# A change to a kernel

A Trainium2 kernel in raw Bass. Each change is traced through the code before it is run; then its result is given, and at the end why.

## The inputs

From the reference program:

~~~python
D_MODEL = 1024
BATCH = 1
SEQ = 512
DEPTH = 1
GRID_W = 64
CTX_LEN = 256
D_FF = 2816
MACARON_WEIGHT = 0.5
S5_WIDTH = 512
S5_GROUP = 16
S5_GROUPS = S5_WIDTH // S5_GROUP
S5_STATE = 64
GLA_HEADS = 4
GLA_DK = 64
GLA_DV = 128
GLA_KEY = GLA_HEADS * GLA_DK
GLA_VAL = GLA_HEADS * GLA_DV
GLA_GATE_RANK = 16
GLA_GATE_NORM = 16.0
GLA_CHUNK = 64
N_DIR = 2
N_BRANCH = 2
N_MOD = 9
RMS_EPS = 1e-6
D_IN = S5_WIDTH + 2 * GLA_KEY + 2 * GLA_VAL + N_DIR * GLA_GATE_RANK + N_BRANCH * D_MODEL
kernel_name = 'hybrid_s5_gla_macaron_dit_layer'
f32 = jnp.float32
~~~

The reference program's inputs, by name, type and shape:

~~~text
x: float32 [1, 512, 1024]
c: float32 [1, 1024]
ctx: float32 [1, 256, 1024]
c_ctx: float32 [1024]
ada_w: float32 [1, 1024, 9216]
ada_b: float32 [1, 9216]
ffn1_norm: float32 [1, 1024]
ffn1_w_gate: float32 [1, 1024, 2816]
ffn1_w_up: float32 [1, 1024, 2816]
ffn1_w_down: float32 [1, 2816, 1024]
mix_norm: float32 [1, 1024]
w_in: float32 [1, 1024, 4128]
s5_lambda_re: float32 [1, 2, 32, 64]
s5_lambda_im: float32 [1, 2, 32, 64]
s5_log_dt: float32 [1, 2, 32]
s5_b_re: float32 [1, 2, 32, 64, 16]
s5_b_im: float32 [1, 2, 32, 64, 16]
s5_c_re: float32 [1, 2, 32, 16, 64]
s5_c_im: float32 [1, 2, 32, 16, 64]
s5_d: float32 [1, 512]
s5_glu_w: float32 [1, 512, 512]
s5_glu_b: float32 [1, 512]
s5_out: float32 [1, 512, 1024]
gla_gate_up: float32 [1, 2, 16, 256]
gla_gate_b: float32 [1, 2, 256]
gla_norm: float32 [1, 512]
gla_out: float32 [1, 512, 1024]
w_o: float32 [1, 1024, 1024]
ffn2_norm: float32 [1, 1024]
ffn2_w_gate: float32 [1, 1024, 2816]
ffn2_w_up: float32 [1, 1024, 2816]
ffn2_w_down: float32 [1, 2816, 1024]
final_norm: float32 [1024]
~~~

## The kernel

This version passes the check below. Parts that the changes do not touch are left out, as marked.

~~~python
from contextlib import ExitStack
import math
import numpy as np
import concourse.bass as bass
from concourse import mybir
F32 = mybir.dt.float32
F32R = mybir.dt.float32r
I32 = mybir.dt.int32
ALU = mybir.AluOpType
ACT = mybir.ActivationFunctionType
AX = mybir.AxisListType
P = 128
D = 1024
KD = D // P
FF = 2816
NL, NC = 512, 256
NT = NL + NC
EPS = 1e-6
G, GC, SP5 = 32, 16, 64
W5 = G * GC
NDIR = 2
DG = NDIR * G
# ... lines 23 to 55 left out
        self.reps, self.tiles, self.side, self.segs, self.units, self.jobs = reps, tiles, side, segs, units, jobs
# ... lines 57 to 61 left out
def _parts(spec):
    parts, segs, units, jobs = [], 0, 0, 0
    for reps, tiles, side, late in spec:
        p = Part(reps, tiles, side, late, segs, units, jobs)
        parts.append(p)
        segs, units, jobs = segs + reps, units + reps * p.useg, jobs + reps * p.jseg
# ... lines 68 to 80 left out
QUARTERS = 4
QW = D // QUARTERS
# ... lines 83 to 94 left out
ADA_RING = 2
# ... lines 96 to 116 left out
UNIT, JOB = {}, {}
def x_job(t):
    return JOB["x_first"] + t if t < 4 else JOB["x_rest"] + t - 4
def _number(table, parts):
    n = 0
    for name, count in parts:
        table[name] = n
        n += count
    table["end"] = n
# ... lines 126 to 134 left out
Y_BUFFERS = 6
MERGE_ORDER = [("y", 0), ("y", 1), ("mb", 0), ("y", 2), ("mb", 1), ("mb", 2), ("y", 3), ("mb", 3), ("yt", 0), ("mb", 4), ("yt", 1),
# ... lines 137 to 143 stand in the diff
              ("end", 0)])
NADA = 9 * KD
# ... lines 146 to 236 left out
def build(nc, a, out):
# ... lines 238 to 245 left out
    def place(name, shape, dt, at=None):
# ... lines 247 to 253 left out
    KB = 1024
# ... lines 255 to 259 left out
    h_at = top[0]
    h_hi = place("h_hi", [P, KD, NT], F32R)
# ... lines 262 to 266 left out
    vt = place("vt", [P, P], F32)
    mod = place("mod", [P, NADA, 2], F32)
    amul = place("amul", [P, 3, KD, 2], F32)
# ... lines 270 to 276 left out
    gn_in = place("gn_in", [4, P], F32)
# ... lines 278 to 283 left out
    scratch_at = top[0]
# ... lines 285 to 292 left out
    s5_at = top[0] - 2 * NT * 4
    ada_at = (nc.sbuf_usable_end - 4 * (ADA_RING + 2) * D) // 64 * 64
# ... lines 295 to 354 left out
    gate_b = place("gate_b", [P, KD, NL], F32, at=h_at)
    mb = place("mb", [P, KD, NL], F32, at=h_at + 16 * KB)
    yb_hi = place("yb_hi", [P, 4, NL], F32R, at=h_at + 32 * KB)
    yb_lo = place("yb_lo", [P, 4, NL], F32R, at=h_at + 40 * KB)
    gate_a = place("gate_a", [P, KD, NL], F32, at=scratch_at)
# ... lines 360 to 366 stand in the diff
    ada_row = place("ada_row", [P, 2, 2 * QW], F32, at=ada_at + 4 * ADA_RING * D)
    cs_wide = place("cs_wide", [P, KD, STRIP], F32, at=ada_at + 4 * ADA_RING * D + 4 * KB)
    def quarter_tile(g, q):
        return ada_q[q if q < 3 else 1][g]
    s5p = [s5_at]
# ... lines 372 to 389 left out
    s5t_at = s5p[0]
    bp = prep("bp", [P, 4, CH, GC])
    cp = prep("cp", [P, 2, 4, 9, GC])
# ... lines 393 to 399 stand in the diff
    st_at = s5_at + 2 * NT * 4
    tx_hi = place("tx_hi", [P, 2, HK, HT], F32R, at=st_at)
    tx_lo = place("tx_lo", [P, 2, HK, HT], F32R, at=st_at + 8 * KB)
    part_sb = place("part_sb", [P, 2, 3, HT], F32, at=st_at + 16 * KB)
    assert st_at + 22 * KB <= ada_at
    wsum = place("wsum", [P, 2, 2, HK * P], F32, at=ada_at)
# ... lines 406 to 420 left out
    def lat(j):
        return ps[:, 2 * (j % 4), :]
    def ctx_(j):
        return ps[:, 2 * (j % 4) + 1, :]
# ... lines 425 to 439 left out
    def lam_p(c):
        return ps[:, 2 * c + 1, :].rearrange("p (k g) -> p k g", g=DG)
# ... lines 442 to 452 stand in the diff
        return part.late and f == part.tiles - 1
# ... lines 454 to 491 left out
    with ExitStack() as es:
        def sem(name):
            return es.enter_context(nc.semaphore(name))
        job_done = sem("job_done")
        slot_read = [sem(f"slot_read{s}") for s in range(4)]
# ... lines 497 to 501 left out
        def gate_loaded(t):
            return 2 * 16 if t < QUARTERS else 16
        ada_here = [sem(f"ada_here{s}") for s in range(ADA_RING)]
# ... lines 505 to 510 stand in the diff
        consts = sem("consts")
        small_in = sem("small_in")
# ... lines 513 to 522 left out
        cols_ok = sem("cols_ok")
# ... lines 524 to 553 left out
        xn_ok = sem("xn_ok")
        h_hi_ok = sem("h_hi_ok")
        h_ok = sem("h_ok")
# ... lines 557 to 559 left out
        s5_act = sem("s5_act")
# ... lines 561 to 618 left out
        def wait_read(eng, j):
            if j >= 4:
                eng.wait_ge(slot_read[j % 4], j // 4)
        def was_read(eng, j):
            eng.wait_ge(slot_read[j % 4], j // 4 + 1)
        def is_done(eng, j):
            eng.wait_ge(job_done, j + 1)
# ... lines 626 to 643 left out
        SMALL = 6
# ... lines 645 to 650 left out
        def _(sp):
# ... lines 652 to 667 left out
            def first_unit(v):
                sp.dma_start(raw(v, KD, P), first_src[v % 2][:, :, P * (v // 2):P * (v // 2) + P]).then_inc(w_here[v], 16)
            ada_cols_src = a["ada_w"][0].rearrange("(k p) c -> p k c", p=P)
            def quarter(q):
                for g in (1, 0):
# ... lines 673 to 684 stand in the diff
                gs = bass.ds(i * 8, 8)
                for d in range(NDIR):
                    for q, name in enumerate(("s5_b_re", "s5_b_im")):
# ... lines 688 to 690 left out
                    for q, name in enumerate(("s5_c_re", "s5_c_im", "s5_c_re")):
                        sp.dma_start(c_in[:, d, q, :], a[name][0, d, gs].rearrange("g c p -> (g c) p"))\
                            .then_inc(s5_in, 16)
            def ffn(first, pre, parts, with_ada):
# ... lines 695 to 697 left out
                def seg(part, i):
# ... lines 699 to 704 left out
                    for v in range(2 * tiles):
                        if with_ada and part.segs + i == 0 and v < JOINT:
                            continue
                        s = (u0 + v) % 4
                        sp.wait_ge(w_split, n + (v + 1))
                        sp.dma_start(raw(s, KD, P), gu_src[v % 2][:, :, bass.ds(i * (SEG * P) + (f0 + v // 2) * P, P)])\
# ... lines 711 to 717 stand in the diff
                            for k in ((0,), (1,), (), (), (), (), (), (2, 3, 4))[v]:
                                ada_tile(ADA_MIX + 1, k)
                    for v in range(part.downs):
                        if part.segs + i == 0:
# ... lines 722 to 754 left out
            for d in range(2):
                for r in (RANK * d, RANK * (2 + d), RANK * (4 + d), RANK * (6 + d)):
                    sp.dma_start(gate_up[r:r + RANK, d, :], a["gla_gate_up"][0, d]).then_inc(small_in, 16)
# ... lines 758 to 760 left out
            sp.wait_ge(xn_ok, 2 * KD)
# ... lines 762 to 858 left out
        def _(pool):
            pool.sem_inc(w_split, 4)
# ... lines 861 to 888 left out
            def ffn(units, jobs, parts_, fresh):
                def seg(part, i):
                    js = Seg(jobs + part.jobs, part.tiles, part.side)
# ... lines 892 to 897 stand in the diff
                                user = JOB["wo_b"] + v
                            pool.wait_ge(job_done, i * part.jseg + (user + 1))
# ... lines 900 to 905 left out
            while n < UNIT["ffn2"]:
                if n == UNIT["k"]:
                    pool.wait_ge(h_ok, KD + 3)
# ... lines 909 to 935 left out
            for k in range(KD):
                was_read(pool, last_job("down", 1, k))
                pool.tensor_scalar(xg[:, k, HALF[1]], x[:, k, HALF[1]], vt[:, 96 + k:97 + k], None, ALU.mult).then_inc(xgb_ok, 1)
        @block.tensor
        def _(pe):
# ... lines 941 to 967 left out
            def turn_vecs():
                j = JOB["vec"]
# ... lines 970 to 972 left out
            def keep_busy(n):
                for _ in range(n):
# ... lines 975 to 998 stand in the diff
                pe.wait_ge(root_inv, 1)
# ... lines 1000 to 1008 stand in the diff
                transpose(lam_cols(1), lam_in[:, 1, :]).then_inc(job_done, 1)
            pe.wait_ge(consts, 11)
            for t in range(4):
                turn_x(t)
# ... lines 1013 to 1028 stand in the diff
                if v % 2 == 0:
                    if v == 0:
# ... lines 1031 to 1086 left out
            def spread(o, tiles, made):
# ... lines 1088 to 1135 left out
            def ffn(units, jobs, parts, n, norms, act_base):
                two = n == NT
                def seg(part, i):
# ... lines 1139 to 1145 left out
                    def joint_hi(v, k):
                        pe.wait_ge(h_hi_ok, KD * norms + k + 1)
# ... lines 1148 to 1152 left out
                    def joint_lo(v, k):
                        pe.wait_ge(h_ok, KD * norms + k + 1)
# ... lines 1155 to 1163 left out
                    def joint_step(vs, k):
                        for v in vs:
                            joint_hi(v, k)
                        for v in vs:
                            joint_lo(v, k)
                    if joint:
                        joint_start(0)
                        joint_start(1)
                        joint_step((0, 1), 0)
                        joint_step((0, 1), 1)
                        row_products(1, 1)
                        row_products(1, 0)
                        joint_start(2)
# ... lines 1177 to 1196 stand in the diff
                            if v == 0:
                                first_jobs(un, js.jobs)
# ... lines 1199 to 1202 left out
                        nth = part.segs + i
# ... lines 1204 to 1275 left out
                    def act_here(k):
                        pe.wait_ge(act_lo_ok, i * SEG + (act_base + part.segs * SEG + k + 1))
# ... lines 1278 to 1354 left out
            for k in range(KD):
                pe.wait_ge(h_hi_ok, KD + k + 1)
# ... lines 1357 to 1366 left out
                pe.wait_ge(h_ok, KD + k + 1)
# ... lines 1368 to 1717 left out
        def _(act):
            own = [0]
            def link(ins):
                own[0] += 1
                ins.then_inc(act_own, 1)
                act.wait_ge(act_own, own[0])
# ... lines 1724 to 1730 left out
                act.dma_start(vecs[r0:r0 + n, :], src.rearrange("(r p) -> r p", p=P)).then_inc(vec_in, 16)
                r0 += n
# ... lines 1733 to 1738 stand in the diff
                row_squares(t)
            act.wait_ge(ms_ok, 6)
            act.activation(root[:, :], root[:, :], ACT.Sqrt, bias=eps[:, :], scale=1.0 / D).then_inc(root_ok, 1)
            j = JOB["vec"]
            is_done(act, j)
            act.activation(vt[:, :], lat(j)[:, 0:P], ACT.Copy).then_inc(slot_read[j % 4], 2)
            was_read(act, j)
            for v, row in enumerate((104, 112)):
                ins = act.activation(cs_wide[:, :, v], vt[:, row:row + 8], ACT.Silu)
            ins.then_inc(silu_c, 1)
# ... lines 1749 to 1778 stand in the diff
                    cv = ctx_(j).rearrange("p (d q c) -> p d q c", d=NDIR, q=2)
                    for o, q, sg in ((cm, 0, nsgn), (cms, 1, sgn)):
                        act.activation(o[:, :, :, :].rearrange("p d g c -> p d (g c)"), cv[:, :, q, :], ACT.Copy,
                                       scale=sg[:, 0:1])
                act.activation(bt_sb[:, :, :].rearrange("p g c -> p (g c)"), lat(j), ACT.Copy)\
# ... lines 1784 to 1804 left out
            def fold_copies(g):
# ... lines 1806 to 1811 left out
                act.activation(fold_sb[64:P, 0:w], other[0:64, 0:w], ACT.Copy).then_inc(fold_copied, 1)
# ... lines 1813 to 1819 left out
            def ffn(jobs, parts, n, act_base, blocks_of_h=None, tile_hi=None):
                def seg(part, i):
                    js = Seg(jobs + part.jobs, part.tiles, part.side)
                    g = ADA_START + part.segs + i
                    for f in range(part.tiles):
# ... lines 1825 to 1843 left out
                        if by_banks(part, f):
                            act.wait_ge(gu_half_ok, 1)
                            act.activation(*(t[:, 0, :] for t in (dst, src)), ACT.Copy).then_inc(act_half_ok, 1)
                            dst, src = (t[:, 1, :] for t in (dst, src))
                        act.wait_ge(gu_ok, i * SEG + (act_base + part.segs * SEG + f + 1))
# ... lines 1849 to 1856 stand in the diff
                                .then_inc(k_out, 16)
                    if n == NT and ADA_START < g < ADA_MIX:
# ... lines 1859 to 1862 left out
                    for i in range(part.reps):
                        seg(part, i)
# ... lines 1865 to 1872 stand in the diff
                was_read(act, JOB["norm1"] - 2 * KD + k)
                if k >= 2:
# ... lines 1875 to 1878 left out
            act.activation(root[:, 0:4], rows_lat(), ACT.Sqrt, bias=eps[:, :], scale=1.0 / D).then_inc(root_lat, 1)
# ... lines 1880 to 1884 left out
            act.wait_ge(cols_ok, 2)
            ctx_square(0)
            ctx_square(1)
            for k in range(KD):
                act.wait_ge(xn_ok, KD + k + 1)
                act.activation(h_hi[:, k, 0:NL], gu[:, k % 2, 0:NL], ACT.Identity, bias=mod[:, 24 + k, 0:1])\
                    .then_inc(h_hi_ok, 1)
# ... lines 1892 to 1896 left out
            act.activation(root[:, 4:6], rows_ctx(), ACT.Sqrt, bias=eps[:, :], scale=1.0 / D).then_inc(root_ctx, 1)
# ... lines 1898 to 1919 left out
            act.activation(glr[64:P, P:384], ctx_(j)[0:64, 0:NC], ACT.Copy).then_inc(slot_read[j % 4], 1)
            for q in range(2):
                evac_tokens(JOB["k"] + q, kt[:, q, :], NT, P)
            def softplus(p):
# ... lines 1924 to 1927 left out
                act.activation(g[:, :].rearrange("p (b c) -> p b c", b=2), both(GJ["z", p], 384), ACT.Abs,
                               bias=vt[:, 124 + 2 * (p % 2) + p // 2:125 + 2 * (p % 2) + p // 2]).then_inc(z_abs, 1)
                act.wait_ge(z_abs, p + 1)
                link(act.activation(g[:, :], g[:, :], ACT.Exp, scale=-1.0))
                act.activation(g[:, :], g[:, :], ACT.Ln, bias=ones[:, 0:1]).then_inc(z_a, 1)
            def decays(p):
# ... lines 1934 to 1939 left out
                act.activation(g_c[:, 0:NL], g_c[:, 0:NL], ACT.Exp, scale=1.0 / 16).then_inc(e_a, 1)
            def take_v(t):
                j = JOB["vt"] + t
                is_done(act, j)
                act.activation(v_sb[:, t, :], lat(j), ACT.Copy).then_inc(slot_read[j % 4], 1)
# ... lines 1945 to 1950 left out
            def take_u(p):
# ... lines 1952 to 1955 left out
                act.activation(u_t[:, q, :, c], by_place[:, ::-1, :], ACT.Copy).then_inc(slot_read[j % 4], 1)
            def take_out(p, parts=range(4)):
                for t in parts:
# ... lines 1959 to 1964 left out
                    act.sem_inc(o_ok, 1)
# ... lines 1966 to 1996 left out
            act.activation(r_sb[:, 0, :], lat(GJ["r", 0]), ACT.Copy).then_inc(slot_read[GJ["r", 0] % 4], 1)
# ... lines 1998 to 2016 left out
            for name, b, j in CHUNK_JOBS:
# ... lines 2018 to 2022 left out
                elif name == "r":
                    act.activation(r_sb[:, R_ORDER[b], :], lat(j), ACT.Silu).then_inc(slot_read[j % 4], 1)
                    if b == 3:
                        act.wait_ge(o_rs, 1)
                        act.activation(oms[:, :], oms[:, :], ACT.Sqrt, bias=eps[:, :], scale=1.0 / DV).then_inc(o_rs, 1)
                else:
# ... lines 2029 to 2034 left out
                    act.activation(xs[:, 0:nctx, dgs], ctxs, ACT.Copy).then_inc(slot_read[j % 4], 1)
# ... lines 2036 to 2039 left out
            for c in range(4):
                was_read(act, CJ["ybt", c])
                act.activation(yb_hi[:, c, :], r_sb[:, c, :], ACT.Copy).then_inc(ybh_ok, 1)
# ... lines 2043 to 2058 left out
            for c in range(4):
                j = MJ["glu", c]
                is_done(act, j)
                act.activation(lat(j), lat(j), ACT.Sigmoid, bias=vt[:, 120 + c:121 + c]).then_inc(glu_sig, 1)
# ... lines 2063 to 2065 left out
            for t in range(KD):
                act.wait_ge(m32_ok, t + 1)
                act.activation(m_hi[:, t, :], lat(JOB["ma"] + t), ACT.Copy).then_inc(mh_ok, 1)
# ... lines 2069 to 2083 left out
            def hi_half(h, k):
                c = HALF[h]
                act.wait_ge((xn_ok, xnb_ok)[h], (2 * KD, 0)[h] + k + 1)
                act.activation(h_hi[:, k, c], xn_tile(k), ACT.Identity, bias=mod[:, 48 + k, 0:1])\
                    .then_inc((h_hi_ok, hb_hi_ok)[h], 1)
# ... lines 2089 to 2092 left out
            act.wait_ge(cols_ok, 3)
# ... lines 2094 to 2104 left out
            def copy_h(n):
                if n == 0:
                    act.wait_ge(hb_ok, KD)
                for b in range(2):
                    act.activation(odd_bank(1 - n, b), two(h_hi[:, HK * n:HK * n + HK, HT:2 * HT], b).bitcast(F32), ACT.Copy)                        .then_inc(h_copied, 1)
            def tile_hi(t):
                for b in range(2):
                    act.wait_ge(t_made, 2 * t + b + 1)
                    act.activation(two(t_hi(T_ORDER[t]), b), odd_bank(T_BANKS[t], b), ACT.Copy).then_inc(t_hi_ok, 1)
# ... lines 2114 to 2119 left out
            def copy_a21(q):
# ... lines 2121 to 2126 left out
                act.activation(ps[:, 3, :], raw_block(q, 1, 0), ACT.Copy).then_inc(a21_copied, 1)
# ... lines 2128 to 2131 left out
            def prepare(b):
# ... lines 2133 to 2136 left out
                if kind == "down":
                    raw_here(act, stage_unit("down", n) + i // 2)
                    act.activation(down_half(w_hi, b), raw_down(n, i), ACT.Copy).then_inc(block_hi, 1)
                else:
# ... lines 2141 to 2144 left out
                    act.activation(half_of(w_hi, b), block_source(n, i), ACT.Copy).then_inc(block_hi, 1)
            def group(q):
                m = q // 2
                def part(i, bank):
# ... lines 2149 to 2151 left out
                    act.activation(part_sb[:, q % 2, i, :], bank_of(q, bank), ACT.Copy).then_inc(part_ok, 1)
                def quarter(n):
# ... lines 2154 to 2163 left out
                    else:
                        act.wait_ge(gated_ok, 4 * m + n + 1)
                        act.activation(act_hi[:, 2 * (m % 2) + t, c], src, ACT.Copy).then_inc(gated_hi, 1)
# ... lines 2167 to 2188 left out
            for k in range(KD):
                last_square(0, k)
                act.activation(xg[:, k, HALF[0]], x[:, k, HALF[0]], ACT.Copy, scale=vt[:, 96 + k:97 + k]).then_inc(xg_ok, 1)
# ... lines 2192 to 2209 left out
        def _(dve):
            own = [0]
            def link(ins):
                own[0] += 1
                ins.then_inc(dve_own, 1)
                dve.wait_ge(dve_own, own[0])
            TT, TS, STT = dve.tensor_tensor, dve.tensor_scalar, dve.scalar_tensor_tensor
# ... lines 2217 to 2228 left out
            dve.sem_inc(b_out, 16)
            dve.sem_inc(k_out, 16)
            for q in range(2):
                dve.sem_inc(c_out[q], 16)
# ... lines 2233 to 2245 stand in the diff
                link(TS(f[7], f[5], 1.0 / TWO_PI, ROUND, ALU.mult, ALU.add))
                link(TS(f[7], f[7], -ROUND, None, ALU.add))
                link(STT(f[6], f[7], -PI_1, f[5], ALU.mult, ALU.add))
                link(STT(f[6], f[7], -PI_2, f[6], ALU.mult, ALU.add))
                link(STT(f[6], f[7], -PI_3, f[6], ALU.mult, ALU.add))
                TS(th, f[6], PI_MAX, -PI_MAX, ALU.min, ALU.max).then_inc(s5_dve, 1)
                link(TT(f[12], lr, lr, ALU.mult))
                link(TT(f[13], li, li, ALU.mult))
                link(TT(f[12], f[12], f[13], ALU.add))
                link(dve.reciprocal(f[12], f[12]))
            def s5_roots():
                dve.wait_ge(s5_act, 4)
                dve.memset(pr[:, 0, :], 1.0)
                dve.memset(pis[:, 0, :], 0.0)
                TT(pr[:, 1, :], f[8], f[11], ALU.mult)
                link(TT(f[9], f[8], f[9], ALU.mult))
                link(TS(f[13], pr[:, 1, :], -1.0, None, ALU.add))
                link(TT(f[14], f[13], lr, ALU.mult))
                link(TT(f[15], f[9], li, ALU.mult))
                link(TT(f[14], f[14], f[15], ALU.add))
                TT(coef[:, 0, :], f[14], f[12], ALU.mult)
                link(TT(f[15], f[13], li, ALU.mult))
                link(TT(f[13], f[9], lr, ALU.mult))
                link(TT(f[15], f[13], f[15], ALU.subtract))
                link(TT(f[15], f[15], f[12], ALU.mult))
                TS(coef[:, 1, :], f[15], sgn[:, 0:1], None, ALU.mult)
                link(dve.tensor_copy(pis[:, 1, :], f[9]))
            def s5_powers():
                for n in (1, 2, 4):
                    re, im = pr[:, 1:n + 1, :], pis[:, 1:n + 1, :]
                    re_n, im_n = (w[:, n:n + 1, :].to_broadcast([P, n, DG]) for w in (pr, pis))
                    t = [s5t[:, 4 * q:4 * q + n, :] for q in range(4)]
                    TT(t[0], re, re_n, ALU.mult)
                    TT(t[1], im, im_n, ALU.mult)
                    TT(t[2], re, im_n, ALU.mult)
                    link(TT(t[3], im, re_n, ALU.mult))
                    TT(pr[:, n + 1:2 * n + 1, :], t[0], t[1], ALU.subtract)
                    link(TT(pis[:, n + 1:2 * n + 1, :], t[2], t[3], ALU.add))
                link(TS(pis[:, :, :], pis[:, :, :], sgn[:, 0:1], None, ALU.mult))
                dve.tensor_copy(lam8[:, 0, :], pr[:, 8, :])
                link(TS(lam8[:, 1, :], pis[:, 8, :], -1.0, None, ALU.mult))
# ... lines 2287 to 2328 left out
            def s5_lags(i, h, j, read):
# ... lines 2330 to 2340 left out
                STT(kf[:, 7, :], strip_eye[:, :], dg5[:, b:b + 1], kf[:, 7, :], ALU.mult, ALU.add).then_inc(k_ok, 1)
            def ada_add(g, k):
# ... lines 2343 to 2345 left out
                for v in range(ada_vecs(g)):
# ... lines 2347 to 2349 left out
                    else:
                        dve.wait_ge(acc_ok, ada_added(g, k - 1) + v + 1)
                        STT(acc, tile, cs[:, k, v:v + 1], acc, ALU.mult, ALU.add).then_inc(acc_ok, 1)
# ... lines 2353 to 2378 left out
            def scale_cols(q, g_row):
                n = ada_vecs(3 * q + 1)
                STT(amul[:, q, :, 0:n], mod[:, 24 * q + 8:24 * q + 16, 0:n], 1.0,
                    vt[:, g_row:g_row + 8].unsqueeze(2).to_broadcast([P, 8, n]), ALU.add, ALU.mult).then_inc(cols_ok, 1)
# ... lines 2383 to 2397 left out
            def norm(q, n):
# ... lines 2399 to 2401 left out
                def xn(k):
                    if k >= 2:
                        dve.wait_ge(h_ok, KD * q + k - 1)
                    for c, v in parts:
                        ins = STT(gu[:, k % 2, c], x[:, k, c], amul[:, q, k, v:v + 1], rstd(j, c), ALU.mult, ALU.mult)
                    ins.then_inc(xn_ok, 1)
                    if k == KD - 1:
                        dve.wait_ge(xn_ok, KD * q + KD)
                        dve.sem_inc(slot_read[(j + 1) % 4], 1)
                dve.wait_ge(cols_ok, q + 1)
                xn(0)
                for k in range(KD):
                    if k + 1 < KD:
                        xn(k + 1)
                    dve.wait_ge(xn_ok, KD * q + k + 1)
# ... lines 2417 to 2489 left out
            def st_group(q):
# ... lines 2491 to 2493 left out
                def gated(n):
# ... lines 2495 to 2500 left out
                    STT(val, val, 0.5, silu[:, t, HT * h:HT * h + HT], ALU.mult, ALU.mult).then_inc(gated_ok, 1)
# ... lines 2502 to 2592 left out
            def ffn(jobs, parts, n, q, act_base):
                def seg(part, i):
# ... lines 2595 to 2604 left out
                    for f_ in range(tiles):
                        jg, ju = js.gu(2 * f_), js.gu(2 * f_ + 1)
                        if part.side:
                            if f_ == 0:
                                read(js.side(0))
                                dve.sem_inc(s5_in_used, 1)
# ... lines 2611 to 2624 left out
                        if by_banks(part, f_):
                            up_a, sl_a = up[:, 0, :], sl[:, 0, :]
                            STT(up_a, up_a, 0.5, sl_a, ALU.mult, ALU.mult).then_inc(gu_half_ok, 1)
                            up_b, sl_b = up[:, 1, :], sl[:, 1, :]
                            STT(up_b, up_b, 0.5, sl_b, ALU.mult, ALU.mult).then_inc(gu_ok, 1)
# ... lines 2630 to 2633 left out
                        else:
                            STT(up, up, 0.5, sl, ALU.mult, ALU.mult).then_inc(gu_ok, 1)
                        dve.wait_ge(gu_ok, i * SEG + (a0 + f_ + 1))
                        dve.wait_ge(act_hi_ok, i * SEG + (a0 + f_ + 1))
                        TT(lo, up, hi.bitcast(F32), ALU.subtract).then_inc(act_lo_ok, 1)
                        dve.wait_ge(act_lo_ok, i * SEG + (a0 + f_ + 1))
                        dve.sem_inc(slot_read[ju % 4], 1)
                        if nth == 0 and q:
                            for k in range(*((0, 2), (4, 6), (7, 8), (8, 8))[f_]):
                                ada_add(ADA_MIX + 1, k)
                            tiles_of_h(f_)
                            for k in ((2, 3), (6,), (), ())[f_]:
                                ada_add(ADA_MIX + 1, k)
# ... lines 2647 to 2656 stand in the diff
                                s5_b(i, f_ + 1)
                            done(j)
                            s5_lags(i, f_, j, lambda: read(j))
                        if ada_here_now:
                            for e in ((0,), (1, 2), (3, 4), (5, 6))[f_]:
                                ada_add(ADA_START + nth, e)
                    assert not part.side or s5_n[0] == S5_LINKS
# ... lines 2664 to 2699 left out
            def late_down(js):
# ... lines 2701 to 2716 left out
                dve.wait_ge(cols_ok, 2)
# ... lines 2718 to 2734 left out
            def mixer_scaled(k):
                if k >= 2:
                    dve.wait_ge(h_ok, KD + k - 1)
                STT(gu[:, k % 2, 0:NL], x[:, k, 0:NL], amul[:, 1, k, 0:1], rstd_lat(), ALU.mult, ALU.mult).then_inc(xn_ok, 1)
            def mixer_low(k):
                dve.wait_ge(xn_ok, KD + k + 1)
                dve.wait_ge(h_hi_ok, KD + k + 1)
                STT(h_lo[:, k, 0:NL], gu[:, k % 2, 0:NL], mod[:, 24 + k, 0:1], h_hi[:, k, 0:NL].bitcast(F32),
                    ALU.add, ALU.subtract).then_inc(h_ok, 1)
            def norm_mixer():
# ... lines 2745 to 2756 left out
                def xn_ctx(k):
                    if k >= 2:
                        dve.wait_ge(hc_ok, k - 1)
                    STT(gu[:, k % 2, c], x[:, k, c], amul[:, 1, k, 1:2], rstd_ctx(), ALU.mult, ALU.mult).then_inc(xnc_ok, 1)
                xn_ctx(0)
                for k in range(KD):
# ... lines 2763 to 2766 left out
                    STT(h_lo[:, k, c], gu[:, k % 2, c], mod[:, 24 + k, 1:2], h_hi[:, k, c].bitcast(F32),
                        ALU.add, ALU.subtract).then_inc(hc_ok, 1)
# ... lines 2769 to 2786 stand in the diff
                        last = TS(scaled[:, k, t], scaled[:, k, t], amul[:, 0, k, v:v + 1], mod[:, k, v:v + 1], ALU.mult, ALU.add)
                    last.then_inc(xn_ok, 1)
            def quarter_low(q):
                for k in (2 * q, 2 * q + 1):
                    dve.wait_ge(h_hi_ok, k + 1)
                    TT(h_lo[:, k, :], scaled[:, k, :], h_hi[:, k, :].bitcast(F32), ALU.subtract).then_inc(h_ok, 1)
            for t in range(6):
# ... lines 2794 to 2804 stand in the diff
                plain_tile(k, j)
            dve.wait_ge(silu_c, 2)
            quarter_mod(0)
            quarter_low(0)
# ... lines 2809 to 2822 stand in the diff
                ti, d = p // 2, p % 2
                j = GJ["z", p]
                gb_col = vt[:, 124 + 2 * d + ti:125 + 2 * d + ti]
                dve.wait_ge(z_abs, p + 1)
                link(TS(g_b[:, :].rearrange("p (b c) -> p b c", b=2), both(j, 384), gb_col, 0.0, ALU.add, ALU.min))
                dve.sem_inc(slot_read[j % 4], 1)
# ... lines 2829 to 2847 left out
            def masked(p):
# ... lines 2849 to 2858 left out
                dve.sem_inc(slot_read[j % 4], 1)
            def states(p):
# ... lines 2861 to 2864 left out
                for half in range(2):
# ... lines 2866 to 2885 left out
                    dve.sem_inc(slot_read[j % 4], 1)
                dve.sem_inc(s_ok, 1)
# ... lines 2888 to 2933 left out
            TT(ov, ov, oms[:, :].unsqueeze(2).to_broadcast([P, 16, DV]), ALU.mult).then_inc(ybtok_ok, 1)
# ... lines 2935 to 2985 left out
            dve.tensor_copy(hb[:, :, :], xs[:, NC // CH - 1:NC // CH - 1 + LCH, G:DG][:, ::-1, :]).then_inc(states_ok, 1)
# ... lines 2987 to 3140 left out
~~~

## The check

Each version is built for the chip and then run in the instruction-level simulator with its race detector on. The run must end, and the outputs must be finite and agree with the reference within bounds. A version can fail by a data race, a semaphore race, a deadlock, NaN or inf, wrong values, a read of memory that it has not written, or a refusal by the build. The simulator fills memory that was never written with NaN and refuses most reads of bytes that still belong to an earlier tile.

## Change 1, to the kernel above

~~~diff
--- before.py
+++ after.py
@@ -137,7 +137,7 @@
                ("mb", 5), ("mb", 6), ("glu", 0), ("glu", 1), ("glu", 2), ("glu", 3), ("mb", 7)]
 def y_load(h, b):
     return 2 * b + h
-_number(JOB, [("x_first", 4), ("vec", 1), ("x_rest", 2), ("skip", 3), ("spread", 1), ("open", 1),
+_number(JOB, [("x_first", 4), ("vec", 1), ("x_rest", 2), ("lam", 1), ("skip", 2), ("spread", 1), ("open", 1),
               ("ffn1", FFN1_JOBS), ("norm1", 0), ("q0", 1), ("q1", 1), ("glr", 1), ("k", 2), ("z0", 1), ("z1", 1),
               ("v", 4), ("u0", 1), ("vt", 6), ("gla", GLA_JOBS), ("chunks", 23), ("gb", 6), ("ga", 8), ("merge", len(MERGE_ORDER)),
               ("ma", KD), ("wo", KD), ("ada7", 1), ("wo_b", 4), ("ffn2", FFN2_JOBS),
@@ -360,7 +360,7 @@
     m_hi = place("m_hi", [P, KD, NL], F32R, at=scratch_at)
     m_lo = place("m_lo", [P, KD, NL], F32R, at=v_at + 8 * KB)
     x_in = place("x_in", [P, 6, D], F32, at=h_at)
-    quarter_at = ((h_at + 32 * KB, h_at + 40 * KB), (scratch_at + 32 * KB, scratch_at + 24 * KB), (ada_at, scratch_at + 40 * KB))
+    quarter_at = ((h_at + 32 * KB, h_at + 40 * KB), (scratch_at + 32 * KB, scratch_at + 24 * KB), (ada_at, h_at + 40 * KB))
     ada_q = [[place(f"ada_q{b}_{g}", [P, KD, QW], F32, at=quarter_at[b][g]) for g in range(2)] for b in range(3)]
     squares = place("squares", [P, 6, D], F32, at=scratch_at)
     scaled = place("scaled", [P, KD, NT], F32, at=scratch_at)
@@ -393,7 +393,7 @@
     ptmp = prep("ptmp", [P, 4, 9, GC])
     bt_sb = prep("bt_sb", [P, 4, P])
     s5t = place("s5t", [P, 16, DG], F32, at=s5t_at)
-    assert scratch_at + 48 * KB <= s5t_at
+    assert scratch_at + 40 * KB <= s5_at + 4 * KB
     lam_in = place("lam_in", [DG, 2, P], F32, at=s5t_at + 4 * KB)
     out_sb = place("out_sb", [P, 4, D], F32, at=h_at)
     xg = place("xg", [P, KD, NL], F32, at=h_at + 16 * KB)
@@ -442,11 +442,11 @@
     def scan_part(c, shape):
         return ps[:, 5 + 2 * c, 0:int(np.prod(shape))].rearrange("p (k g) -> p k g", g=DG)
     def lam_cols(q):
-        return ctx_(JOB["open"])[:, P + DG * q:P + DG * q + DG]
+        return lat(JOB["lam"])[:, DG * q:DG * q + DG]
     def gn_cols():
-        return ctx_(JOB["open"])[:, 2 * P:2 * P + 4]
-    def open_cols(q):
-        return ctx_(JOB["open"])[:, 8 * q:8 * q + 8].rearrange("p (g c v) -> p g c v", g=2, c=2)
+        return lat(JOB["lam"])[:, P:P + 4]
+    def open_cols(q, g):
+        return ctx_(JOB["open"])[:, 8 * q + 4 * g:8 * q + 4 * g + 4].rearrange("p (c v) -> p c v", c=2)
     def turned(c):
         return (lat, ctx_)[c % 2](MJ["yt", c // 2])
     def by_banks(part, f):
@@ -505,6 +505,7 @@
         row_made = sem("row_made")
         row_ok = sem("row_ok")
         cols_made = sem("cols_made")
+        mod_ok = sem("mod_ok")
         acc_ok = sem("acc_ok")
         fold_copied = sem("fold_copied")
         folded = sem("folded")
@@ -673,12 +674,13 @@
                     c = g * D + q * QW
                     sp.dma_start(quarter_tile(g, q)[:, :, :], ada_cols_src[:, :, c:c + QW]).then_inc(ada_here0[g][q], 16)
             first_unit(0)
+            first_unit(1)
             quarter(0)
-            first_unit(1)
             first_unit(2)
             quarter(1)
+            sp.wait_ge(row_made, 2)
             quarter(2)
-            sp.wait_ge(row_made, 2)
+            sp.wait_ge(row_made, 3)
             quarter(3)
             def s5_batch(i):
                 sp.wait_ge(s5_in_used, i + 1)
@@ -711,7 +713,7 @@
                             .then_inc(w_here[s], 16)
                         if with_ada and part.segs + i == 0:
                             if v == 3:
-                                sp.wait_ge(row_made, 3)
+                                sp.wait_ge(row_made, 4)
                             for k in ((), (), (), (0, 1), (), (2, 3), (4,), (5, 6))[v]:
                                 ada_tile(ADA_START, k, k < ADA_RING)
                         if not with_ada and part.segs + i == 0:
@@ -892,6 +894,8 @@
                     for v in range(part.useg):
                         n = units + part.units + v
                         pool.wait_ge(w_here[n % 4], i * (4 * part.useg) + 16 * (n // 4 + 1))
+                        if fresh and n == 2:
+                            pool.wait_ge(h_ok, 2)
                         if not fresh or n >= 4:
                             user = js.gu(v - 4) if v >= 4 else js.jobs - KD + 2 * v + 1
                             if not fresh and part.segs + i == 0 and v < 4:
@@ -975,24 +979,27 @@
                     pe.matmul(ctx_(JOB["ffn1"])[:, 0:P], ident[:, :], ident[:, :], start=True, stop=True)
             def row_products(q, g):
                 j = JOB["open"]
-                if g and q:
-                    pe.wait_ge(row_ok, q)
+                if q or not g:
+                    pe.wait_ge(row_ok, q + (q > 0 or g == 0))
                 pe.wait_ge(ada_here0[g][q], 16)
                 for k in range(KD):
                     r = STRIP * (k % 4)
                     last = pe.matmul(lat(j)[r:r + STRIP, QW * g:QW * g + QW], cs_wide[:, k, :], quarter_tile(g, q)[:, k, :],
                                      start=(k < 4), stop=(k >= 4))
-                if g == 0:
+                if g == 0 or q == 0:
                     last.then_inc(row_made, 1)
-            def turn_rows(q):
+            def turn_rows(q, groups=(1, 0)):
                 j = JOB["open"]
-                pe.wait_ge(row_ok, q + 1)
-                for g in range(2):
+                pe.wait_ge(row_ok, q + 2 - (q == 0 and groups == (1,)))
+                for g in groups:
                     for c in range(2):
                         at = 8 * q + 4 * g + 2 * c
                         last = pe.matmul(ctx_(j)[:, at:at + 2], ada_row[:, q % 2, QW * g + P * c:QW * g + P * c + P], strip_eye[:, 0:2],
                                          start=True, stop=True)
-                last.then_inc(cols_made, 1)
+                if q < QUARTERS - 1:
+                    last.then_inc(cols_made, 1)
+                else:
+                    last.then_inc(job_done, 1)
             def spread_roots():
                 j = JOB["spread"]
                 wait_read(pe, j)
@@ -1000,9 +1007,9 @@
                 for t in range(6):
                     o = both(j, 384)[:, t // 3, P * (t % 3):P * (t % 3) + P]
                     last = pe.matmul(o, root[:, t:t + 1].to_broadcast([P, P]), ident[:, :], start=True, stop=True)
-                last.then_inc(job_done, 4)
+                last.then_inc(job_done, 3)
             def turn_lambda():
-                j = JOB["open"]
+                wait_read(pe, JOB["lam"])
                 pe.wait_ge(small_in, 16 * SMALL)
                 transpose(lam_cols(0), lam_in[:, 0, :])
                 transpose(gn_cols(), gn_in[:, :])
@@ -1013,16 +1020,21 @@
             turn_vecs()
             for t in range(4, 6):
                 turn_x(t)
+            turn_lambda()
             spread_roots()
             wait_read(pe, JOB["open"])
             wait_read(pe, JOB["ffn1"])
+            keep_busy(8)
             pe.wait_ge(silu_c, 1)
             row_products(0, 1)
+            keep_busy(3)
+            turn_rows(0, (1,))
             keep_busy(6)
             row_products(0, 0)
-            keep_busy(3)
-            turn_rows(0)
-            keep_busy(6)
+            keep_busy(2)
+            pe.wait_ge(mod_ok, 1)
+            turn_rows(0, (0,))
+            keep_busy(8)
             def s5_side(i, v, j):
                 h = v // 2
                 pe.wait_ge(bp_ok, i * 8 + (v + 1))
@@ -1177,20 +1189,20 @@
                         joint_step((2,), 0)
                         turn_rows(1)
                         joint_step((2,), 1)
-                        joint_step((0, 1, 2), 2)
+                        joint_step((0,), 2)
                         row_products(2, 1)
                         row_products(2, 0)
-                        joint_step((0, 1), 3)
+                        joint_step((1,), 2)
                         turn_rows(2)
-                        joint_step((2,), 3)
-                        joint_step((0, 1, 2), 4)
+                        joint_step((2,), 2)
+                        joint_step((0, 1, 2), 3)
                         row_products(3, 1)
                         row_products(3, 0)
-                        joint_step((0,), 5)
+                        joint_step((0,), 4)
                         turn_rows(3)
-                        joint_step((1, 2), 5)
+                        joint_step((1, 2), 4)
+                        joint_step((0, 1, 2), 5)
                         joint_step((0, 1, 2), 6)
-                        turn_lambda()
                         joint_step((0, 1, 2), 7)
                     for v in range(joint, 2 * tiles):
                         if not two and part.segs + i == 0 and v < 3:
@@ -1733,6 +1745,13 @@
             def row_squares(t):
                 act.wait_ge(x_here[t], 16)
                 act.activation(squares[:, t, :], x_in[:, t, :], ACT.Square, accum_out=root[:, t:t + 1]).then_inc(ms_ok, 1)
+            for q, name in enumerate(("s5_lambda_re", "s5_lambda_im")):
+                for h in range(2):
+                    act.dma_start(lam_in[:, q, SP5 * h:SP5 * h + SP5], a[name][0].rearrange("d g p -> (d g) p"))\
+                        .then_inc(small_in, 16)
+            act.dma_start(s5t[:, 0, :], a["s5_log_dt"][0].rearrange("d g -> (d g)").partition_broadcast(P))\
+                .then_inc(small_in, 16)
+            act.dma_start(gn_in[:, :], a["gla_norm"][0].rearrange("(r p) -> r p", p=P)).then_inc(small_in, 16)
             act.wait_ge(consts, 11)
             act.activation(oms[:, 0:1], eps[:, :], ACT.Sqrt)
             for t in range(6):
@@ -1749,30 +1768,26 @@
             for v, row in enumerate((104, 112)):
                 ins = act.activation(cs[:, :, v], vt[:, row:row + 8], ACT.Silu)
             ins.then_inc(silu_c, 1)
-            def small_loads():
-                for q, name in enumerate(("s5_lambda_re", "s5_lambda_im")):
-                    for h in range(2):
-                        act.dma_start(lam_in[:, q, SP5 * h:SP5 * h + SP5], a[name][0].rearrange("d g p -> (d g) p"))\
-                            .then_inc(small_in, 16)
-                act.dma_start(s5t[:, 0, :], a["s5_log_dt"][0].rearrange("d g -> (d g)").partition_broadcast(P))\
-                    .then_inc(small_in, 16)
-                act.dma_start(gn_in[:, :], a["gla_norm"][0].rearrange("(r p) -> r p", p=P)).then_inc(small_in, 16)
-            for q in range(QUARTERS):
-                act.wait_ge(row_made, q + 1)
-                if q >= 2:
-                    act.wait_ge(cols_made, q - 1)
-                act.activation(ada_row[:, q % 2, :], lat(JOB["open"]), ACT.Copy).then_inc(row_ok, 1)
-                for k in (2 * q, 2 * q + 1):
-                    act.wait_ge(xn_ok, k + 1)
-                    act.activation(h_hi[:, k, :], scaled[:, k, :], ACT.Copy).then_inc(h_hi_ok, 1)
-                if q == 0:
-                    small_loads()
             def s5_trig():
                 act.wait_ge(s5_dve, 1)
                 act.activation(s5t[:, 8, :], s5t[:, 4, :], ACT.Exp).then_inc(s5_act, 1)
                 act.activation(s5t[:, 9, :], s5t[:, 6, :], ACT.Sin).then_inc(s5_act, 1)
                 link(act.activation(s5t[:, 10, :], s5t[:, 6, :], ACT.Abs))
                 act.activation(s5t[:, 11, :], s5t[:, 10, :], ACT.Sin, bias=halfpi[:, :], scale=-1.0).then_inc(s5_act, 1)
+            act.wait_ge(small_in, 16 * SMALL)
+            act.activation(s5t[:, 1, :], s5t[:, 0, :], ACT.Exp).then_inc(s5_act, 1)
+            for q in range(QUARTERS):
+                for g in (1, 0) if q == 0 else (0,):
+                    act.wait_ge(row_made, q + 2 - g)
+                    if q >= 2:
+                        act.wait_ge(cols_made, q)
+                    c = slice(QW * g, QW * g + QW) if q == 0 else slice(0, 2 * QW)
+                    act.activation(ada_row[:, q % 2, c], lat(JOB["open"])[:, c], ACT.Copy).then_inc(row_ok, 1)
+                for k in (2 * q, 2 * q + 1):
+                    act.wait_ge(xn_ok, k + 1)
+                    act.activation(h_hi[:, k, :], scaled[:, k, :], ACT.Copy).then_inc(h_hi_ok, 1)
+                if q == 0:
+                    s5_trig()
             def s5_side(i, f, j):
                 act.wait_ge(b_out, i * 64 + 16 * (f + 1))
                 if f == 0:
@@ -1849,8 +1864,6 @@
                         act.activation(dst, src, ACT.Copy).then_inc(act_hi_ok, 1)
                         if blocks_of_h:
                             blocks_of_h(f)
-                        if n == NT and part.segs == 0 and f == 0:
-                            s5_trig()
                         if part.side and f % 2:
                             act.wait_ge(k_ok, i * 2 + (f // 2 + 1))
                             act.dma_start(k_scr[bass.ds(i * 2 + f // 2, 1)].rearrange("b p l c -> (b p) l c"), kf[:, :, :])\
@@ -1865,8 +1878,6 @@
             for g in range(4):
                 act.dma_start(dg5[STRIP * g:STRIP * g + GC, :], a["s5_d"][0].rearrange("(b g c) -> g c b", g=4, c=GC)[g],
                               allow_slow_non_contiguous=True).then_inc(skip_in, 16)
-            act.wait_ge(small_in, 16 * SMALL)
-            act.activation(s5t[:, 1, :], s5t[:, 0, :], ACT.Exp).then_inc(s5_act, 1)
             ffn(JOB["ffn1"], PARTS1, NT, 0)
             act.activation(oms[:, 0:1], eps[:, :], ACT.Sqrt)
             for k in range(KD):
@@ -2233,13 +2244,13 @@
             f = [s5t[:, q, :] for q in range(16)]
             dt, lr, li, th = f[1], f[2], f[3], f[6]
             def s5_lambda():
-                j = JOB["open"]
+                j = JOB["lam"]
                 is_done(dve, j)
                 dve.tensor_copy(li, lam_cols(1))
                 dve.tensor_copy(gn[:, :], gn_cols())
                 TS(lr, lam_cols(0), -1e-4, None, ALU.min).then_inc(slot_read[j % 4], 1)
             def s5_angle():
-                was_read(dve, JOB["open"])
+                was_read(dve, JOB["lam"])
                 dve.wait_ge(s5_act, 1)
                 TT(f[4], lr, dt, ALU.mult)
                 link(TT(f[5], li, dt, ALU.mult))
@@ -2647,10 +2658,6 @@
                         if q == 0 and part.segs == 0:
                             for k in ((2, 3, 4), (5, 6), (7,), ())[f_]:
                                 ada_add(ADA_START, k)
-                            if f_ == 2:
-                                s5_roots()
-                            if f_ == 3:
-                                s5_powers()
                         if part.side:
                             j = js.side(2 * f_ + 1)
                             if f_ + 1 < SEG:
@@ -2769,18 +2776,31 @@
             def plain_tile(k, j):
                 by_bank = [t[:, k, :].rearrange("p (b c) -> p b c", b=2) for t in (scaled, x)]
                 return TT(by_bank[0], by_bank[1], both(j, 384), ALU.mult)
+            def quarter_bias(q, g):
+                at = slice(KD * g + 2 * q, KD * g + 2 * q + 2)
+                link(TT(mod[:, at, :], open_cols(q, g), vt[:, at].unsqueeze(2).to_broadcast([P, 2, 2]), ALU.add))
+            def quarter_scale(q):
+                return STT(amul[:, 0, 2 * q:2 * q + 2, :], mod[:, KD + 2 * q:KD + 2 * q + 2, :], 1.0,
+                           vt[:, 72 + 2 * q:74 + 2 * q].unsqueeze(2).to_broadcast([P, 2, 2]), ALU.add, ALU.mult)
             def quarter_mod(q):
-                c = slice(2 * q, 2 * q + 2)
-                dve.wait_ge(cols_made, q + 1)
-                by_group = mod[:, 0:2 * KD, :].rearrange("p (g k) v -> p g k v", g=2)[:, :, c, :]
-                bias = vt[:, 0:2 * KD].rearrange("p (g k) -> p g k", g=2)[:, :, c].unsqueeze(3).to_broadcast([P, 2, 2, 2])
-                link(TT(by_group, open_cols(q), bias, ALU.add))
-                last = STT(amul[:, 0, c, :], mod[:, KD + 2 * q:KD + 2 * q + 2, :], 1.0,
-                           vt[:, 72 + 2 * q:74 + 2 * q].unsqueeze(2).to_broadcast([P, 2, 2]), ALU.add, ALU.mult)
-                if q < QUARTERS - 1:
-                    link(last)
+                if q == 0:
+                    dve.wait_ge(cols_made, 1)
+                    quarter_bias(0, 1)
+                    dve.sem_inc(mod_ok, 1)
+                    link(quarter_scale(0))
+                    dve.wait_ge(cols_made, 2)
+                    quarter_bias(0, 0)
+                elif q < QUARTERS - 1:
+                    dve.wait_ge(cols_made, q + 2)
+                    quarter_bias(q, 1)
+                    quarter_bias(q, 0)
+                    link(quarter_scale(q))
                 else:
-                    last.then_inc(cols_ok, 1)
+                    is_done(dve, JOB["open"])
+                    quarter_bias(q, 1)
+                    quarter_bias(q, 0)
+                    dve.sem_inc(slot_read[JOB["open"] % 4], 1)
+                    quarter_scale(q).then_inc(cols_ok, 1)
                     dve.wait_ge(cols_ok, 1)
                 for k in (2 * q, 2 * q + 1):
                     for t, v in ((slice(0, NL), 0), (slice(NL, NT), 1)):
@@ -2794,11 +2814,12 @@
                 j = x_job(t)
                 is_done(dve, j)
                 dve.tensor_copy(x[:, :, P * t:P * t + P], ps[:, 2 * (j % 4):2 * (j % 4) + 2, :].rearrange("p b (k c) -> p (b k) c", c=P))\
-                    .then_inc(slot_read[j % 4], 2 if t in (3, 4) else 1)
+                    .then_inc(slot_read[j % 4], 2 if t == 4 else 1)
             dve.wait_ge(root_ok, 1)
             dve.reciprocal(root[:, :], root[:, :]).then_inc(root_inv, 1)
             for t in (0, 3, 4, 5):
                 was_read(dve, x_job(t))
+            s5_lambda()
             j = JOB["spread"]
             is_done(dve, j)
             for k in range(PLAIN):
@@ -2809,14 +2830,18 @@
             for k in range(PLAIN, KD):
                 last = plain_tile(k, j)
             last.then_inc(slot_read[j % 4], 1)
-            for q in range(1, QUARTERS):
-                quarter_mod(q)
-                quarter_low(q)
+            quarter_mod(1)
+            quarter_low(1)
+            quarter_mod(2)
+            quarter_low(2)
+            s5_angle()
+            quarter_mod(3)
+            quarter_low(3)
             dve.sem_inc(s5_in_used, 1)
-            s5_lambda()
+            s5_roots()
             for k in range(2):
                 ada_add(ADA_START, k)
-            s5_angle()
+            s5_powers()
             ffn(JOB["ffn1"], PARTS1, NT, 0, 0)
             norm_mixer()
             def take_logits(p):
~~~

### Trace

1. The hunks, in order.
 - JOB: `lam` takes job 7, `skip` keeps 8 and 9; `spread` 10, `open` 11 and `ffn1` 12 are unmoved.
 - `quarter_at`: quarter 2, group 1 moves to `h_at + 40 * KB`; the assert changes.
 - `lam_cols`/`gn_cols` move to `lat(JOB["lam"])`; `open_cols` takes a group.
 - `mod_ok` is new.
 - SP: load order; waits of `row_made` 2, 3, 4.
 - Pool: at n == 2 waits `h_ok` 2.
 - PE: `row_products`, `turn_rows`, `spread_roots`, `turn_lambda` counts and places; joint schedule.
 - ACT: small loads and `s5t[:, 1, :]` move early; `s5_trig` moves into the quarter loop.
 - DVE: `s5_lambda`, `s5_angle`, `s5_roots`, `s5_powers` move; `quarter_mod` splits; slot counts change.

2. Job counts. Before, spread added 4 to `job_done` (7 to 11) and `turn_lambda` made 12. Now lam makes 8, spread adds 3 for 11, and `turn_rows(3)` makes 12. These are all PE instructions in program order, and matmuls complete in order. `is_done(dve, JOB["open"])` asks 12, met by `turn_rows(3)` before the last joint steps. The count closes.

3. Slot 3. Job 3 gives 1 (`2 if t == 4 else 1`), lam gives 1 and open gives 1. PE's `wait_read` for lam asks 7 // 4 = 1, and for open 11 // 4 = 2. Skip job 8 is covered by the vec read's 2, and skip 9 by x job 5's 2. Bank 6 is free of x job 3 before the lambda transposes. The total of 3 equals the old total of 2 + 1.

4. Small inputs. ACT issues four lambda loads, one `s5t[:, 0, :]` and one `gn_in`, six in all, against SMALL = 6. PE and ACT both wait for 96. The producers are issued earlier on ACT with nothing in front that needs PE's later work. The `Exp` then gives `s5_act` 1, before the trig's increments. This closes.

5. Reused quarter tile. Can loading quarter 2 overwrite quarter 0, group 1 at h_at + 40 KB while it is being read? `row_made` is 1 after products (0,1) and 2 after (0,0), and SP waits for 2. Quarter 3 reuses quarter 1's tiles and waits for 3, which products (1,0) give. `h_lo[5]` spans 39 to 42 KB and overlaps the tile, but `quarter_low(2)` follows `turn_rows(2)`, which follows products (2,·) on PE. The overlap is ordered.

6. Quarter 0. PE products (0,1) give `row_made` 1. ACT, g = 1, waits 0 + 2 - 1 = 1, copies 256 columns and gives `row_ok` 1. PE `turn_rows(0, (1,))` waits 0 + 2 - 1 = 1 and gives `cols_made` 1. Products (0,0) wait `row_ok` 1, so ACT's read of bank 6 is over before PE writes there. They give `row_made` 2, ACT g = 0 waits 2, and `row_ok` becomes 2.

7. DVE `quarter_mod(0)` waits `cols_made` 1, reads bank 7 under `link`, and increments `mod_ok`. PE waits for that before `turn_rows(0, (0,))`, which waits `row_ok` 2 and gives `cols_made` 2. DVE then finishes `scaled[0:2]`, with `xn_ok` 2. ACT writes `h_hi[0:2]`, and `quarter_low(0)` gives `h_ok` 2, so Pool's new wait is met. No bank 7 conflict appears: the next PE write there waits `row_ok` 3, which lies behind ACT's `xn_ok` waits.

8. The trig on ACT. After `h_hi` for k = 0, 1 the loop body runs `if q == 0: s5_trig()`. Its first line is `act.wait_ge(s5_dve, 1)`. Who raises `s5_dve` to 1, and when? The printed source is `TS(th, f[6], PI_MAX, ...).then_inc(s5_dve, 1)` in `s5_angle`. Since ACT is a strict in-order queue, nothing for q = 1 runs on it until that increment.

9. DVE's order is `quarter_mod(0)`, `quarter_low(0)`, the remaining plain tiles, then `quarter_mod(1)`, `quarter_low(1)`, `quarter_mod(2)`, `quarter_low(2)`, and only then `s5_angle()`. Is anything in front dependent on ACT's q = 1 trip? `quarter_mod(1)` takes the `elif` and does `dve.wait_ge(cols_made, q + 2)`, that is 3.

10. `cols_made` stands at 2 after both halves of quarter 0. The third comes from PE's `turn_rows(1)`, whose wait is `pe.wait_ge(row_ok, q + 2 - ...)` with q == 1, so the subtracted term is 0 and it asks 3.

11. `row_ok` stands at 2 after ACT's q = 0 trip. The third is the ACT copy in the q = 1 trip, which waits `row_made` 3. PE reaches that value: products (1,1) and (1,0) wait, besides their loads, only `row_ok` 2, and the joint steps for k = 0, 1 in front need `h_hi_ok` and `h_ok` 2. ACT itself has not left `s5_trig`, however.

12. The cycle is closed: ACT waits for `s5_dve` 1 from DVE; DVE waits for `cols_made` 3 from PE; PE waits for `row_ok` 3 from ACT. Before the change `s5_trig` ran inside ffn1 after the first tile, with `s5_angle` in front on DVE, so no such loop existed. An unseen early increment of `s5_dve` would open the cycle, but none is printed, so the printed producer is the one that counts.

13. The remaining places. Quarters 2 and 3 use `cols_made` 2 and 3 on ACT and 4 on DVE, which are consistent if reached. `s5_roots` waits `s5_act` 4, matching one `Exp` plus three trig increments. The exact addresses of the prep tiles are left out and do not affect the loop.

14. The early reuse and bank accesses are ordered by counts. The circular wait needs no special timing and blocks every schedule in the first quarter transition, ahead of any output. The forecast is a hang with ACT on `s5_dve`, DVE on `cols_made` and PE on `row_ok`.

Verdict before the run: it deadlocks (chance of passing: 2 in 100).

### Result

The version deadlocked.

~~~text
DeadlockException: Deadlock detected!
simulate(): machine quiescent with 60 timeline(s) still parked — deadlock:
  core 0 I-10987: parked on SemWait { wait: SyncWait { sync_type: semaphore, id: 192, ant_name: Some("s5_dve"), wait_mode: sem_ge_imm, wait_value: Some(1), wait_reg: None }, receive_overhead_ns: 8 }
  core 0 I-12860: parked on SemWait { wait: SyncWait { sync_type: semaphore, id: 131, ant_name: Some("cols_made"), wait_mode: sem_ge_imm, wait_value: Some(3), wait_reg: None }, receive_overhead_ns: 7 }
[cut]
~~~

## Trying a fix

Step 12 found this fault: `s5_dve` at 1 is ACT's wait in `s5_trig`, and `cols_made` at 3 is DVE's in `quarter_mod(1)`. PE's `row_ok` wait is not in the cut message. The trig belongs in trip 2, matching `s5_angle()` after `quarter_low(2)`.

~~~diff
--- before.py
+++ after.py
@@ -1787,5 +1787,5 @@
                     act.wait_ge(xn_ok, k + 1)
                     act.activation(h_hi[:, k, :], scaled[:, k, :], ACT.Copy).then_inc(h_hi_ok, 1)
-                if q == 0:
+                if q == 2:
                     s5_trig()
             def s5_side(i, f, j):
~~~

ACT now copies quarters 1 and 2 before it waits for the angle. `quarter_low(2)` needs only `h_hi_ok` 6, already given by then, so `s5_angle` can raise `s5_dve`. ACT's last trip, `turn_rows(3)` and `quarter_mod(3)` follow, and `s5_roots` still finds `s5_act` 4. No count or address changes. The remaining risk is a second fault in the early S5 work or the reused tiles that the hang hid; the printed orders show none. Chance of passing: 88 in 100.

The patched version passed the check.

The pass confirms that ACT, DVE and PE get through all four quarters once the trig stands in trip 2; the patched version was not run on a chip. The patch cures the fault. It gives up the trig's place beside quarter 0, but keeps it ahead of `ffn`. By the printed waits, `s5_angle()` moved in front of `quarter_mod(1)` would break the cycle too (not run). The remaining hunks passed together, so none is proven alone.

## Why change 1 failed

The code decides this: a wait placed on an in-order engine in front of work that the awaited increment needs can never be met. Before the change, `s5_trig()` stood in `ffn`, behind all four ACT trips, so it held back no copy that DVE needed to reach `s5_angle()`.

Moving the trig to q = 1 alone would not do (not run): with `s5_angle()` after `quarter_low(2)`, `quarter_mod(2)` waits `cols_made` 4, which needs `row_ok` 4 from the q = 2 trip, queued behind the trig.

A chip would hang too: the cycle depends on no timing, ACT's queue is strict FIFO, and the Trainium skill's hang page lists unsatisfiable semaphore waits as a cause.

The trace in hindsight. The forecast was right, and steps 8 to 12 decided it. Recounted, `row_ok` and `cols_made` both stand at 2 after quarter 0, `job_done` runs 7, 8, 11, 12, and slot 3 receives 1 + 1 + 1 = 3. Step 5's "`h_lo[5]` spans 39 to 42 KB" rests on the placement of `h_lo`, which is left out. Step 12's remark on an unseen increment of `s5_dve` is settled by the message, since the wait for 1 was never met. The patched version's pass shows that the job renumbering, slot counts and tile reuse hold under the check.

To carry over. When a wait on another engine moves earlier in an in-order queue, list every wait that the other engine meets before the awaited increment, and check that none needs, directly or through a third engine, work queued behind the moved wait.
